# A change to a kernel

A Trainium2 kernel in Tile. Each change is traced through the code before it is run; then its result is given, and at the end why.

## The inputs

From the reference program:

~~~python
D_MODEL = 1024
BATCH = 1
SEQ = 1024
DEPTH = 1
CHUNK = 64
D_MIX = 2 * D_MODEL
SSD_WIDTH = D_MIX // 2
SSD_HEAD_DIM = 64
SSD_HEADS = SSD_WIDTH // SSD_HEAD_DIM
SSD_GROUPS = 2
SSD_STATE = 128
SSD_CONV = 4
SSD_XBC = SSD_WIDTH + 2 * SSD_GROUPS * SSD_STATE
ML_WIDTH = D_MIX - SSD_WIDTH
ML_HEADS = 8
ML_HEAD_DIM = ML_WIDTH // ML_HEADS
ML_CONV = 4
IN_COLS = (SSD_WIDTH + SSD_XBC + SSD_HEADS) + (4 * ML_WIDTH + 2 * ML_HEADS)
MOE_GROUPS = 4
EXPERTS_PER_GROUP = 8
N_EXPERTS = MOE_GROUPS * EXPERTS_PER_GROUP
TOP_K = 2
D_EXPERT = D_MODEL // 2
EPS = 1e-6
STAB_INIT = -1e30
HY_WIDTH = 512
HY_GROUPS = 8
HY_ORDER = 2
HY_EMB = 33
HY_BANDS = (HY_EMB - 1) // 2
HY_FILT_HIDDEN = 64
HY_FAST_DECAY = 0.3
HY_SLOW_DECAY = 1.5
HY_DECAY_TARGET = 1e-2
HY_MAX_DECAY = math.log(HY_DECAY_TARGET) / HY_FAST_DECAY
HY_MIN_DECAY = math.log(HY_DECAY_TARGET) / HY_SLOW_DECAY
HY_COLS = 3 * HY_WIDTH
RW_WIDTH = 512
RW_HEAD = 64
RW_HEADS = RW_WIDTH // RW_HEAD
RW_LORA_W = 64
def setup_inputs(seed=0):
    out = dict(first_inputs(seed))
    for name, value in second_inputs(seed + 1).items():
        if name != "x":
            out[name + "_2"] = value
    return out
def setup_inputs(seed=0):
    import zlib
    import numpy as np
    out = dict(_drawn_inputs(seed))
    spreads = {}
    factors = {'ssd_norm_w': 2.738,
     'ml_conv_b': 3.201,
     'ml_i_bias': 64.0,
     'ml_norm_w': 3.235,
     'router_g_b': 13.501,
     'router_e_b': 4.642,
     'rw_w2_2': 5.351,
     'rw_a0_2': 8.0,
     'rw_k_k_2': 25.177,
     'rw_k_a_2': 4.755,
     'rw_gn_w_2': 8.0,
     'rw_gn_b_2': 30.002,
     'ln1_b_2': 2.794,
     'ln2_b_2': 2.881,
     'norm2_w': 2.953,
     'hy_conv_b_2': 3.834,
     'hy_sin_freq_2': 3.174}
    for name, (base, spread) in spreads.items():
        noise = np.random.default_rng([zlib.crc32(name.encode()), seed]).standard_normal(out[name].shape)
        drawn = base * np.exp(spread * noise) if base else spread * noise
        out[name] = __import__('jax').numpy.asarray(drawn.astype(out[name].dtype))
    for name, factor in factors.items():
        out[name] = (out[name] * factor).astype(out[name].dtype)
    return out
~~~

## The kernel

This version passes the check below. Parts that the changes do not touch are left out, as marked.

~~~python
import math
from contextlib import ExitStack
import concourse.bass as bass
import concourse.tile as tile
from concourse import mybir
import concourse._compat as _compat
def _quiet(msg, *args, **kwargs):
    pass
_compat.warn_once_per_call_stack = _quiet
_compat.log.warn_once_per_call_stack = _quiet
try:
    bass.log.warn_once_per_call_stack = _quiet
# ... lines 13 to 21 left out
PSUM = bass.MemoryType.PSUM
DRAM = bass.MemoryType.DRAM
P = 128
D = 1024
L = 1024
# ... lines 27 to 36 left out
class Kern:
# ... lines 38 to 90 left out
    def split(self, h, l, raw, scale=None, eng=None):
# ... lines 92 to 106 left out
    def strassen(self, pg, fr, wr, p, load, operand, first, tok=False, nC=3, pool=()):
# ... lines 108 to 110 left out
        if tok:
            half = lambda x: x
# ... lines 113 to 115 left out
        else:
            half = lambda x: x.rearrange("p k (m c) -> p k m c", m=2)
# ... lines 118 to 169 left out
        for _ in range(3):
# ... lines 171 to 174 left out
    def rstd1(self, pool, var, eps, name, scale=1.0):
# ... lines 176 to 182 left out
        for _ in range(3):
# ... lines 184 to 194 left out
    def block1(self):
# ... lines 196 to 198 left out
        xs_d, z_d, v_d, o_d, y_d, yn_d = (dt_(n) for n in ("xs_d", "z_d", "v_d", "o_d", "y_d", "yn_d"))
# ... lines 200 to 211 left out
        with ExitStack() as cA:
            pst = cA.enter_context(tc.tile_pool(reuse_waits="tile", name="pst1", bufs=1, space=PSUM))
            pg = cA.enter_context(tc.tile_pool(reuse_waits="tile", name="pg", bufs=2, space=PSUM))
            with ExitStack() as cB:
                psm = cB.enter_context(tc.tile_pool(reuse_waits="tile", name="psm", bufs=1, space=PSUM))
                gm = self.ahead.enter_context(tc.tile_pool(reuse_waits="tile", name="gates2", bufs=1, side="right"))
                gt = gm.tile([P, GATES], F32, name="gates")
# ... lines 219 to 226 left out
                sp = cS.enter_context(tc.tile_pool(reuse_waits="tile", name="ssd", bufs=2, side="right"))
# ... lines 228 to 330 left out
    def in_1(self, w_in, xs_d, z_d, v_d, o_d, bc_d, q_d, k_d, g_d):
        nc, tc, I = self.nc, self.tc, self.I
        with ExitStack() as cB:
# ... lines 334 to 340 left out
            with tc.tile_pool(reuse_waits="tile", name="xload", bufs=1, side="right") as xp:
# ... lines 342 to 352 left out
                for g in ((0, 1), (2, 3), (4, 5, 6, 7)):
# ... lines 354 to 358 left out
                    for n, c in enumerate(g):
# ... lines 360 to 384 left out
            def products(c0, tok, first=False):
# ... lines 386 to 393 left out
                for blocks, Cs in self.strassen(pg, fr, wr, p, load, operand, first, tok, 4, (4, 5, 3)):
                    if later:
                        later.pop(0)()
                    yield blocks, Cs
            def tokmajor(c0, dst, gate=0, first=False):
                for _, Cs in products(c0, True, first):
                    pass
                for m, C in enumerate(Cs):
                    for j in range(2):
                        pending.append(lambda C=C[:, j], t0=j * 512 + m * 256, j=j: stored(C, j, dst[t0:t0 + 256], gate))
            def stored(C, j, dst, gate):
                if gate == 2:
                    nc.scalar.activation(C, C, AF.Tanh, scale=0.5)
                elif gate == 1:
                    th = us[:, j]
                    nc.scalar.activation(th, C, AF.Tanh, scale=0.5)
                    nc.vector.scalar_tensor_tensor(C, th, 1.0, C, op0=ALU.add, op1=ALU.mult)
                nc.scalar.dma_start(dst.rearrange("(t p) n -> p t n", p=P), C.rearrange("p (t n) -> p t n", t=2))
            tokmajor(0, z_d[:, :512], 1, True)
            us = xr.tile([P, 2, L], F32, name="u", tag="x12")
            with tc.tile_pool(reuse_waits="tile", name="conv", bufs=1, side="right") as tp:
                cw = tp.tile([P, 28, 4], F32, name="cw")
                cb = tp.tile([P, 28], F32, name="cb")
# ... lines 417 to 423 left out
                def conv_silu(x, ct):
                    u = us[:, ct % 2]
                    nc.scalar.activation(u, x, AF.Identity, bias=cb[:, ct:ct + 1], scale=cw[:, ct, 3:4])
                    for j in (1, 2, 3):
                        nc.vector.scalar_tensor_tensor(u[:, j:], x[:, :L - j], cw[:, ct, 3 - j:4 - j], u[:, j:],
                                                       op0=ALU.mult, op1=ALU.add)
                    nc.scalar.activation(x, u, AF.Tanh)
# ... lines 431 to 447 left out
                def chmajor(g):
                    for _, Cs in products(1024 + 512 * g if g < 3 else 2576 + 512 * (g - 3), False):
                        pass
                    for m, C in enumerate(Cs):
                        for i in range(2):
                            pending.append(lambda ct=g * 4 + m * 2 + i, x=C[:, i]: convolved(ct, x))
                tok = iter([(512, z_d[:, 512:], 1), (4624, v_d[:, :512]), (4624 + 512, v_d[:, 512:]),
                            (5648, o_d[:, :512], 2), (5648 + 512, o_d[:, 512:], 2)])
                def gates():
                    gt = p.tile([P, 2, L], F32, name="gt", tag="sC", bufs=4)
                    wg = us[:, 1, :256].rearrange("p (k c) -> p k c", c=32)
                    for o, c0 in ((0, 2560), (16, 6672)):
                        nc.sync.dma_start(wg[:, :, o:o + 16], w_in[:, c0:c0 + 16].rearrange("(k p) c -> p k c", p=P))
                    w = wr.tile([P, 2, 4, 256], F32R, name="sw")
                    wh, wl = (w[:, i, 0].rearrange("p (k c) -> p k c", c=32) for i in range(2))
                    self.split(wh, wl, wg)
                    graw = us[:32, 0]
                    for j, ops in enumerate((((1, 0), (2, 1)), ((5, 0), (1, 0), (3, 1)))):
                        ps = pg.tile([P, 512], F32, name="g", tag="g")
                        self.mm3(ps[:32], [(wh[:, i * 4 + k], wl[:, i * 4 + k], X[o][0][:, k], X[o][1][:, k])
                                           for o, i in ops for k in range(4)])
                        nc.scalar.copy(graw[:, j * 512:j * 512 + 512], ps[:32])
                    pt = psm.tile([P, NT, 32], F32, name="ptg", tag="s")
                    for c in range(NT):
                        nc.tensor.transpose(pt[:, c], graw[:, c * P:(c + 1) * P], self.ident[:32, :32])
                    flat = gt.rearrange("p a b -> p (a b)")
                    self.ssd_gates(self.carve(flat), self.carve(us[:, 1]), psm, pt)
                    nc.sync.dma_start(g_d, flat[:, :GATES])
                for g in range(7):
                    chmajor(g)
                    if g in (0, 1, 2, 4):
                        tokmajor(*next(tok))
                    if g == 5:
                        gates()
                tokmajor(*next(tok))
# ... lines 483 to 500 left out
        X = t2([NT, 24])
# ... lines 502 to 521 left out
        self.S = [None, None]
    def softplus(self, t, X, shape):
# ... lines 524 to 526 left out
        nc.scalar.activation(e, e, AF.Exp, scale=-1.0)
# ... lines 528 to 538 left out
        nc.vector.tensor_scalar(s, X, 0.0, None, op0=ALU.max)
        nc.vector.scalar_tensor_tensor(p, p, 2.0, s, op0=ALU.mult, op1=ALU.add)
        return p
    def ssd_chunk(self, sp, psm, c, bc_d, xs_d, z_d, y_d):
# ... lines 543 to 546 left out
        for g in range(2):
# ... lines 548 to 552 left out
            nc.sync.dma_start(z, z_d[tok, cs])
# ... lines 554 to 602 left out
            nc.scalar.activation(yf, yf, AF.Copy, scale=r)
            nc.sync.dma_start(y_d[tok, cs], yf)
    def mlstm_gates(self, gp, mgt, psm):
# ... lines 606 to 608 left out
        iT = t1([8, L], "iT")
        lT = t1([8, L], "lT")
# ... lines 611 to 639 left out
        for i, src in enumerate((a, inter, mt, wc)):
# ... lines 641 to 660 left out
    def mlstm_chunk(self, mp, psm, c, q_d, k_d, v_d, yn_d):
# ... lines 662 to 674 left out
        C = self.C
        Cn = mp.tile([P, 8, 129], F32, name="Cn") if c < NT - 1 else None
        for h0, n in ((0, 3), (3, 3), (6, 2)):
# ... lines 678 to 700 left out
            if Cn is not None:
# ... lines 702 to 705 left out
                for j in range(n):
                    nc.scalar.activation(kw[:, j], kt[:, j], AF.Copy, scale=self.mg[:, 3, c, h0 + j:h0 + j + 1])
# ... lines 708 to 731 left out
        for h in range(8):
            nc.scalar.activation(y[:, h], nd[:, h, :128], AF.Identity, bias=mb[:, h:h + 1], scale=den[:, h:h + 1])
# ... lines 734 to 746 left out
    def route(self, rq, rp, psm):
# ... lines 748 to 767 left out
        g = t1([P, 2, NT], "gate")
# ... lines 769 to 852 left out
    def expert(self, ep, psm, pst, pg, gi, gate, wg, wu, wd, next_raw):
        nc = self.nc
        X = ep.tile([P, D], F32, name="X")
        nc.gpsimd.memset(X, 0.0)
        nc.gpsimd.indirect_dma_start(out=X, out_offset=None, in_=self.h2_d,
                                     in_offset=bass.IndirectOffsetOnAxis(ap=gi, axis=0),
                                     bounds_check=L - 1, oob_is_err=False)
# ... lines 860 to 874 left out
        yield
        pgu = []
        for w in (wg, wu):
            ps = psm.tile([P, 512], F32, name="pgu", tag="s")
            for q in range(4):
                h, l = wload(w, q)
                for k in range(2):
                    for i, (a, b) in enumerate(((XTh, h), (XTh, l), (XTl, h))):
# ... lines 883 to 885 left out
            yield
        th = ep.tile([P, 512], F32, name="eth", bufs=1)
        nc.scalar.activation(th, pgu[0], AF.Tanh, scale=0.5)
# ... lines 889 to 896 left out
        yield
        py = pg.tile([P, D], F32, name="g", tag="g")
        for q in range(4):
            h, l = wload(wd, q, True)
            for half in range(2):
                sl = slice(half * 512, half * 512 + 512)
                for i, (a, b) in enumerate(((Hh, h), (Hh, l), (Hl, h))):
                    nc.tensor.matmul(py[:, sl], a[:, q], b[:, sl], start=q == 0 and i == 0, stop=q == 3 and i == 2)
        Y = ep.tile([P, D], F32, name="Y", bufs=1)
        nc.scalar.activation(Y, py, AF.Copy, scale=gate)
        nc.gpsimd.indirect_dma_start(out=self.x1_d, out_offset=bass.IndirectOffsetOnAxis(ap=gi, axis=0),
                                     in_=Y, in_offset=None, bounds_check=L - 1, oob_is_err=False,
                                     compute_op=ALU.add)
        yield
    def moe(self):
# ... lines 912 to 914 left out
        with ExitStack() as cD:
# ... lines 916 to 927 left out
            def next_raw(_):
# ... lines 929 to 939 left out
            def start(e):
                x = self.expert(ep, psm, pst, pg, self.idx[:, e:e + 1], self.gcol[:, e:e + 1],
                                *(w[e] for w in W), next_raw)
                next(x)
                return x
            for e in range(32):
                if e == 8:
                    ring, turn = own, 0
                    self.ahead.close()
                    cF = self.fill_pools = ExitStack()
# ... lines 950 to 953 left out
                if e >= 8:
                    next(fill, None)
# ... lines 956 to 958 left out
                next(now)
                if e:
                    next(last)
                next(now)
                if e:
                    next(last)
                last, now = now, ahead
            next(last)
            next(last)
            n = nc.values_load(self.nov[0:1, self.NOV:], min_val=0, max_val=self.NOV,
                               skip_runtime_bounds_check_because=why)
            with tc.If(n > 0):
                with tc.For_i(0, n, 1) as i:
# ... lines 972 to 995 left out
                    for _ in self.expert(ep, psm, pst, pg, ix, gc,
                                         *(w[bass.ds(e, 1)].rearrange("o k c -> (o k) c") for w in W), next_over):
                        pass
        self.dump("h2", self.h2_d)
    def combine(self, xh, xl):
        nc, tc, I = self.nc, self.tc, self.I
        with ExitStack() as c0:
# ... lines 1003 to 1026 left out
    def transpose_split(self, psm, x, xh, xl, c, tag="s"):
# ... lines 1028 to 1034 left out
    def hyena_filters(self, psm, p, w):
# ... lines 1036 to 1039 left out
        feats = w.tile([33, L], F32, name="feats", tag="hA", bufs=1)
        nc.sync.dma_start(feats, T["c_feats"])
        fw = [p.tile([n, 64], F32, name=f"fw{i}") for i, n in enumerate((33, 64, 64))]
# ... lines 1043 to 1057 left out
        for i in range(3):
            a = w.tile([64, L], F32, name="fa", tag="HR", bufs=1)
            n = w.tile([64, L], F32, name="fn", tag="HS", bufs=1)
            for half in range(2):
                sl = slice(half * 512, half * 512 + 512)
# ... lines 1063 to 1071 left out
            h = w.tile([64, L], F32, name="fh", tag="hA", bufs=1)
            nc.scalar.activation(h, a, AF.Sin)
            yield
# ... lines 1075 to 1078 left out
        for o in range(2):
            for half in range(2):
                ch = slice(half * 256, half * 256 + 256)
# ... lines 1082 to 1087 left out
                for b in range(8):
                    win = w.tile([P, 256], F32, name="win")
                    nc.scalar.activation(win, delt[:, ch], AF.Exp, scale=tcol[:, b:b + 1])
# ... lines 1091 to 1103 left out
                    if b % 2:
                        yield
                for kb in range(2):
                    HR = w.tile([P, 4, 256], F32, name="HR", bufs=1)
                    ab, ch_ = self.dft(psm, w, Fh, Fl, sp, kb, "C")
                    _, d = self.dft(psm, w, Fh, Fl, sp, kb, "S", (1,))
# ... lines 1110 to 1114 left out
                    yield
# ... lines 1116 to 1118 left out
                for kb in range(2):
                    HS = w.tile([P, 4, 256], F32, name="HS", bufs=1)
                    ef, gd = self.dft(psm, w, Fh, Fl, sp, kb, "S")
                    _, h_ = self.dft(psm, w, Fh, Fl, sp, kb, "C", (1,))
# ... lines 1123 to 1127 left out
                    yield
# ... lines 1129 to 1140 left out
    def dft(self, psm, w, Fh, Fl, z, kb, kind, rs=(0, 1)):
# ... lines 1142 to 1147 left out
        for up in (0, 2):
            ps = psm.tile([P, n, 256], F32, name="dps", tag="s")
            for i, r in enumerate(rs):
# ... lines 1151 to 1160 left out
    def block2(self, load_x2):
# ... lines 1162 to 1164 left out
        x1_t = dt_([2, P, 4, 512], "hx1_t")
        x2_T = dt_([512, L], "hx2_T")
        tg_d = dt_([2048, L], "tg_d")
        S = {n: dt_(sh, n) for n, sh in (
            ("X", [2, 16, P, 8, P]), ("SC", [2, 16, P, 4, 2 * P]),
            ("NA", [2, 64, 16, 8, 64]), ("H", [4, P, 32, 32]), ("HT", [4, P, 32, 32]),
            ("vt", [L, 512]), ("rkv", [4, 512, L]), ("bv", [512, L]), ("g", [512, L]),
            ("ytok", [2, L, 512]), ("yr", [512, L]))}
        rp = self.b2p = self.stack.enter_context(tc.tile_pool(reuse_waits="tile", name="b2", bufs=1))
        self.WS = rp.tile([64, 2, 8, 16], F32, name="WS")
        with ExitStack() as cA:
            hp = cA.enter_context(tc.tile_pool(reuse_waits="tile", name="x2T", bufs=1))
            xh = hp.tile([P, 8, L], F32R, name="x2h")
            xl = hp.tile([P, 8, L], F32R, name="x2l")
            load_x2(xh, xl)
            for _ in self.fill:
                pass
            self.fill_pools.close()
            wp = cA.enter_context(tc.tile_pool(reuse_waits="tile", name="w2", bufs=2))
            tp = cA.enter_context(tc.tile_pool(reuse_waits="tile", name="cv2", bufs=2))
            pg = cA.enter_context(tc.tile_pool(reuse_waits="tile", name="pg4", bufs=3, space=PSUM))
            w_in = I["w_in_2"][0]
            cT = ExitStack()
            pst = cT.enter_context(tc.tile_pool(reuse_waits="tile", name="pst", bufs=1, space=PSUM))
            cp_ = ExitStack()
            psm = cp_.enter_context(tc.tile_pool(reuse_waits="tile", name="psm4", bufs=2, space=PSUM))
            ri = cp_.enter_context(tc.tile_pool(reuse_waits="tile", name="rwi", bufs=1))
            rk = cp_.enter_context(tc.tile_pool(reuse_waits="tile", name="rwk", bufs=1))
# ... lines 1193 to 1201 left out
            def proj(c0):
                raw = wp.tile([P, 8, P], F32, name="raw2", bufs=2)
                nc.scalar.dma_start(raw, w_in[:, c0:c0 + P].rearrange("(k p) c -> p k c", p=P))
                wh = wp.tile([P, 8, P], F32R, name="wh2")
                wl = wp.tile([P, 8, P], F32R, name="wl2")
                self.split(wh, wl, raw)
                for sl in (slice(0, 512), slice(512, L)):
                    ps = pg.tile([P, 512], F32, name="g", tag="g")
                    self.mm3(ps, [(wh[:, k], wl[:, k], xh[:, k, sl], xl[:, k, sl]) for k in range(8)])
                    yield sl, ps
            def mix3(i):
                dst = tp.tile([P, L], F32, name="cv")
                ed = tp.tile([P, 1], F32, name="edge")
                add = nc.vector.scalar_tensor_tensor
                before, this, after = (ct[:, i, n:n + 1] for n in range(3))
                for sl, ps in proj(i * P if i < 12 else 1536 + (i - 12) * P):
                    a, b = sl.start, sl.stop
                    nc.scalar.activation(dst[:, sl], ps, AF.Identity, bias=ct[:, i, 3:4], scale=this)
# ... lines 1220 to 1227 left out
            self.rwkv_prep(rk, ri, tp, psm, pst, mix3, S)
            cp_.close()
            cTab = ExitStack()
            tab2 = cTab.enter_context(tc.tile_pool(reuse_waits="tile", name="tab2", bufs=1, side="right"))
            cTab1 = ExitStack()
            tab1 = cTab1.enter_context(tc.tile_pool(reuse_waits="tile", name="tab1", bufs=1, side="right"))
            for i in range(12):
                cv = mix3(i)
                if i >= 8:
                    nc.scalar.dma_start(x2_T[(i - 8) * P:(i - 7) * P], cv)
                    continue
                for mb in range(2):
                    pt = pst.tile([P, 4, P], F32, name="pt")
                    for r in range(4):
                        nc.tensor.transpose(pt[:, r], cv[:, mb * 512:mb * 512 + 512].rearrange(
                            "p (m r) -> p r m", r=4)[:, r], self.ident)
                    ev = tp.tile([P, 4, P], F32, name="cev", bufs=1)
                    nc.scalar.copy(ev, pt)
                    nc.scalar.dma_start((v_t if i < 4 else x1_t)[mb][:, :, (i % 4) * P:(i % 4 + 1) * P], ev)
            cT.close()
            c1 = ExitStack()
            psr = c1.enter_context(tc.tile_pool(reuse_waits="tile", name="psr", bufs=1, space=PSUM, side="right"))
            rc = c1.enter_context(tc.tile_pool(reuse_waits="tile", name="rwc", bufs=2, side="right"))
            FG = [pool.tile([P, 2, 4, 2, 256], F32, name=n + "f") for pool, n in ((tab1, "c_dft"), (tab2, "c_idft"))]
            for t, n in zip(FG, ("c_dft", "c_idft")):
                for b in range(2):
                    nc.sync.dma_start(t[:, b], self.const_in[n][:, b])
            self.SV, self.chain_y = [], []
            for d in range(2):
# ... lines 1257 to 1269 stand in the diff
            c2.callback(cTab1.close)
            cH = c2.enter_context(ExitStack())
            psm = cH.enter_context(tc.tile_pool(reuse_waits="tile", name="psh", bufs=3, space=PSUM))
            hyp = cH.enter_context(tc.tile_pool(reuse_waits="tile", name="hyp", bufs=2))
            hyw = cH.enter_context(tc.tile_pool(reuse_waits="tile", name="hyw", bufs=2))
            cN = c2.enter_context(ExitStack())
            psn = cN.enter_context(tc.tile_pool(reuse_waits="tile", name="psn", bufs=1, space=PSUM))
            yt = cN.enter_context(tc.tile_pool(reuse_waits="tile", name="ynt", bufs=1))
# ... lines 1278 to 1284 stand in the diff
                if c >= 10 and c % 2 == 0:
                    next(norm)
                    next(norm)
            c1.close()
            next(norm)
# ... lines 1290 to 1295 stand in the diff
            cH.close()
            cTab.close()
            self.block2_out(S["yr"], m_d, tg_d)
    def rwkv_prep(self, rk, ri, tp, psm, pst, mix3, S):
        nc, I = self.nc, self.I
        col = lambda name, ap, n=4: self._cols(rk, name, ap, n)
        w0 = rk.tile([P, 2, 4], F32, name="w0")
        a0 = rk.tile([P, 2, 4], F32, name="a0")
        w2 = rk.tile([P, 512], F32, name="rw2")
        a2 = rk.tile([P, 512], F32, name="ra2")
        for d in range(2):
# ... lines 1307 to 1330 left out
        for d, (at, ra, sk, rk_) in enumerate((((jm[up], ALU.is_gt), (jm[up], ALU.is_ge), (jm[dn], ALU.is_gt), (jm[dn], ALU.is_ge)),
# ... lines 1332 to 1343 left out
        tw = rk.tile([P, L], F32, name="tw")
        wa = rk.tile([P, L], F32, name="wa")
        nc.scalar.activation(tw, mix3(12 + 12), AF.Tanh)
        nc.gpsimd.tensor_copy(wa, mix3(12 + 13))
        gd = mix3(12 + 14)
        nc.scalar.activation(gd, gd, AF.Tanh, scale=0.5)
        nc.vector.tensor_scalar(gd, gd, 0.5, 0.5, op0=ALU.mult, op1=ALU.add)
        for j in range(4):
            for half in range(2):
                sl = slice(half * 512, half * 512 + 512)
                ps = psm.tile([P, 512], F32, name="gps", tag="s")
                nc.tensor.matmul(ps, g2[:, j * P:(j + 1) * P], gd[:, sl], start=True, stop=True)
                ev = tp.tile([P, 512], F32, name="cev", bufs=1)
# ... lines 1357 to 1361 left out
        def normalised(k, j):
            kk = rk.tile([P, L], F32, name="kkn")
            nc.vector.tensor_scalar(kk, k, kkw[:, j:j + 1], None, op0=ALU.mult)
            pn = pst.tile([P, 8, 2], F32, name="pn", tag="pt")
            for half in range(2):
                sq = tp.tile([P, 512], F32, name="sq", tag="cev", bufs=1)
                nc.scalar.activation(sq, kk[:, half * 512:half * 512 + 512], AF.Square)
                for t in range(4):
                    nc.tensor.matmul(pn[:, half * 4 + t], sq[:, t * P:(t + 1) * P], sel, start=True, stop=True)
# ... lines 1371 to 1373 left out
            for half in range(2):
                sl = slice(half * 512, half * 512 + 512)
                pr = pst.tile([2, 4, P], F32, name="pr", tag="pt")
                for t in range(4):
                    nc.tensor.transpose(pr[:, t], rs[:, half * 4 + t], self.ident)
                rr_ = tp.tile([2, 512], F32, name="rsr", tag="cev", bufs=1)
# ... lines 1380 to 1384 left out
        def inputs(j):
            js = slice(j * P, (j + 1) * P)
            for i in (1, 0, 2):
                cv = mix3(12 + 4 * i + j)
                nc.scalar.dma_start(S["rkv"][i, js], cv)
                if i == 1:
                    normalised(cv, j)
            for q in range(2):
                pt = pst.tile([P, 4, P], F32, name="pt", tag="pt")
                for t in range(4):
                    nc.tensor.transpose(pt[:, t], cv[:, (q * 4 + t) * P:(q * 4 + t + 1) * P], self.ident)
                ev = tp.tile([P, 4, P], F32, name="cev", bufs=1)
                nc.scalar.copy(ev, pt)
                nc.scalar.dma_start(S["vt"][q * 512:q * 512 + 512, js].rearrange("(t p) n -> p t n", p=P), ev)
        def unit(j, hf, d):
# ... lines 1400 to 1405 left out
            if d == 0:
                self._rows = [rk.tile([P, 512], F32, name=n, bufs=2) for n in ("rr", "rkk", "rv", "kk", "kds")]
                for t, i in zip((3, 1, 0, 2), (3, 1, 0, 2)):
# ... lines 1409 to 1414 left out
            nc.scalar.activation(E, ps, AF.Tanh, bias=w0[:, d, j:j + 1], scale=0.5)
# ... lines 1416 to 1418 left out
            nc.scalar.activation(A, ps, AF.Tanh, bias=a0[:, d, j:j + 1], scale=0.5)
# ... lines 1420 to 1426 left out
            nc.scalar.activation(cw, cw, AF.Exp, scale=-1.0)
# ... lines 1428 to 1456 left out
            yield
            for q in range(2):
                SC = rk.tile([P, 4, 6, 64], F32, name="SC", bufs=2)
                qs = slice(hf * 8 + q * 4, hf * 8 + q * 4 + 4)
                for h in range(2):
# ... lines 1462 to 1466 left out
                    nc.vector.tensor_tensor(SC[:, :, 1:6:4] if h else SC[:, :, 0:4:3], ps,
# ... lines 1468 to 1471 left out
                nc.scalar.copy(SC[:, :, 2:5:2], pt.rearrange("p c (h n) -> p c h n", h=2))
                nc.sync.dma_start(S["SC"][d, qs, :, j].rearrange("c p n -> p c n"),
                                  SC[:, :, 2:].rearrange("p c a n -> p c (a n)"))
                nc.sync.dma_start(S["NA"][d, :, qs, j * 2:j * 2 + 2].rearrange("i c h t -> i c (h t)"),
                                  SC[0:64, :, :2].rearrange("i c h t -> i c (h t)"))
                for h in range(2):
                    nc.sync.dma_start(S["X"][d, qs, 64:, j * 2 + h, :64].rearrange("c i t -> i c t"),
                                      SC[64:128, :, h])
# ... lines 1480 to 1485 left out
            yield
        before, invs = None, [self.rwkv_inv(ri, psm, j, S) for j in range(4)]
        for n in range(16):
# ... lines 1489 to 1492 left out
            next(u)
            if before:
                next(before)
            before = u
            for lag in (4, 7, 8):
                if n >= lag and (n - lag) % 4 == 0:
                    next(invs[(n - lag) // 4])
        next(before)
        for inv in invs:
            for _ in inv:
                pass
# ... lines 1504 to 1516 left out
    def rwkv_inv(self, rk, psm, j, S):
# ... lines 1518 to 1541 left out
        yield
        ri, ro = slice(0, 32), slice(32, 64)
        for d in range(2):
# ... lines 1545 to 1565 left out
            yield
    def rwkv_step(self, rc, psr, step, S):
        nc = self.nc
        lo, hi = slice(0, 64), slice(64, 128)
        cc = (step, 15 - step)
        T = []
        for d, c in enumerate(cc):
            SA = rc.tile([P, 8, P], F32, name="cSA", bufs=4)
            nc.sync.dma_start(SA, S["X"][d, c])
            UV = rc.tile([P, 8, 64], F32, name="cUV", bufs=3)
            UV_src = S["vt"][c * 64:c * 64 + 64].rearrange("p (h n) -> p h n", h=8)
            nc.sync.dma_start(UV[hi], UV_src)
            SC = rc.tile([P, 8, P], F32, name="cSC", bufs=4)
            nc.sync.dma_start(SC, S["SC"][d, c].rearrange("p j (h n) -> p (j h) n", h=2))
            nc.sync.dma_start(self.SV[d][hi], UV_src)
            T.append((SA, SC, UV, self.SV[d]))
        X = []
        for SA, SC, UV, SV in T:
            xp = psr.tile([P, 8, 64], F32, name="cxp", tag="x", bufs=2)
            for h in range(8):
# ... lines 1586 to 1592 stand in the diff
                nc.tensor.matmul(up[:, h], SA[hi, h, 64:], x[hi, h], start=True, stop=True)
            nc.scalar.copy(UV[lo], up)
        for d, (SA, SC, UV, SV) in enumerate(T):
            if step < 15:
                sp = psr.tile([64, 8, 64], F32, name="csp", tag="s", bufs=1)
                for h in range(8):
                    nc.tensor.matmul(sp[:, h], SC[:, h, :64], UV[:, h], start=True, stop=True)
                SVn = rc.tile([P, 8, 64], F32, name=f"cSV{d}", bufs=3)
                nc.vector.tensor_tensor(SVn[lo], sp, SV[lo], op=ALU.add)
# ... lines 1602 to 1614 stand in the diff
                nc.tensor.matmul(yp[:, h], SC[:, h, 64:], UV[:, h], start=False, stop=True)
# ... lines 1616 to 1622 stand in the diff
            zt = hyp.tile([P, 8, 256], F32, name="zt")
# ... lines 1624 to 1633 stand in the diff
        Q = nc.gpsimd.tensor_tensor
        ch = slice(half * 256, half * 256 + 256)
        def dft(kb, cs):
            ks = slice(kb * P, (kb + 1) * P)
            pss = []
            for up in (0, 2):
                ps = psm.tile([P, 2, 256], F32, name="dps", tag="h")
                for r in range(2):
                    for mb in range(2):
                        nc.tensor.matmul(ps[:, r], F[:, mb, r + up, cs, ks], zt[:, mb * 4 + r + up],
                                         start=mb == 0, stop=mb == 1)
                pss.append(ps)
            t = [hyw.tile([P, 2, 256], F32, name=f"dev{i}", bufs=1) for i in range(2)]
            for i in range(2):
                nc.scalar.copy(t[i], pss[i])
            a = hyw.tile([P, 2, 256], F32, name=f"da{cs}", bufs=1)
            b = hyw.tile([P, 2, 256], F32, name=f"db{cs}", bufs=1)
# ... lines 1651 to 1656 stand in the diff
            nc.scalar.dma_start(HR, self.hr_d[o, kb][:, :, ch])
            HS = hyw.tile([P, 4, 256], F32, name="hHS")
            nc.scalar.dma_start(HS, self.hs_d[o, kb][:, :, ch])
            ab, ch_ = dft(kb, 0)
            yield
            ef, gd = dft(kb, 1)
            ZR = hyw.tile([P, 4, 256], F32, name="ZR")
            ZS = hyw.tile([P, 4, 256], F32, name="ZS")
            V(ZR[:, 0], ab[:, 0], ab[:, 1], op=ALU.add)
            Q(ZR[:, 1], ab[:, 0], ab[:, 1], op=ALU.subtract)
            V(ZR[:, 2], ch_[:, 0], gd[:, 1], op=ALU.add)
# ... lines 1668 to 1672 left out
            PR = hyw.tile([P, 4, 256], F32, name="PR", bufs=1)
            PS = hyw.tile([P, 4, 256], F32, name="PS", bufs=1)
# ... lines 1675 to 1684 left out
                Q(d2[:, :, 1], s2[:, :, 0], s2[:, :, 1], op=ALU.subtract)
            A, B, Cc, Dd = (ZR[:, i] for i in range(4))
            E_, F_, G_, H_ = (ZS[:, i] for i in range(4))
            U = UV[:, kb]
            V(U[:, 0], A, Cc, op=ALU.add)
            Q(U[:, 2], A, Cc, op=ALU.subtract)
            V(U[:, 1], B, G_, op=ALU.add)
            Q(U[:, 3], B, G_, op=ALU.subtract)
            V(U[:, 4], F_, H_, op=ALU.subtract)
            Q(U[:, 6], F_, H_, op=ALU.add)
            V(U[:, 5], E_, Dd, op=ALU.add)
# ... lines 1696 to 1702 stand in the diff
                nc.scalar.dma_start(x1, x1_t[mb][:, :, ch])
                for r2 in range(2):
                    ps = psm.tile([P, 2, 256], F32, name="ips", tag="h")
                    for i in range(2):
                        r = r2 * 2 + i
                        for n, (kb, cs) in enumerate(((0, 0), (0, 1), (1, 0), (1, 1))):
                            nc.tensor.matmul(ps[:, i], G[:, kb, r, cs, ms], UV[:, kb, cs * 4 + r],
                                             start=n == 0, stop=n == 3)
                    V(zt[:, mb * 4 + r2 * 2:mb * 4 + r2 * 2 + 2], x1[:, r2 * 2:r2 * 2 + 2], ps, op=ALU.mult)
                    yield
        else:
            for t in range(2):
                cht = half * 2 + t
                x2 = hyw.tile([P, 256, 4], F32, name="hx2", tag="hx")
                nc.scalar.dma_start(x2, x2_T[cht * P:(cht + 1) * P].rearrange("p (m r) -> p m r", r=4))
                cs_ = slice(t * P, t * P + P)
                for r2 in range(2):
                    ps = psm.tile([P, 2, 256], F32, name="ips", tag="h")
                    for i in range(2):
                        r = r2 * 2 + i
                        for n, (kb, cs) in enumerate(((0, 0), (0, 1), (1, 0), (1, 1))):
                            nc.tensor.matmul(ps[:, i], UV[:, kb, cs * 4 + r, cs_], G[:, kb, r, cs],
# ... lines 1725 to 1736 stand in the diff
        for q in range(2):
            nc.vector.bn_stats(bs[:, q], x[:, q * 512:q * 512 + 512])
        mv = p.tile([P, 2], F32, name=name + "mv")
        nc.vector.bn_aggr(mv, bs)
        r = self.rstd1(p, mv[:, 1:2], eps, name + "r")
        nc.vector.scalar_tensor_tensor(x, x, mv[:, 0:1], w, op0=ALU.subtract, op1=ALU.mult)
        if pool:
            nc.scalar.activation(x, x, AF.Copy, scale=r)
            nc.gpsimd.tensor_tensor(x, x, b, op=ALU.add)
        else:
            nc.vector.scalar_tensor_tensor(x, x, r, b, op0=ALU.mult, op1=ALU.add)
    def rwkv_norm(self, psn, p, S):
# ... lines 1749 to 1751 left out
        yield
        for t in (3, 4, 2, 5, 1, 6, 0, 7):
# ... lines 1754 to 1772 left out
            for h in range(8):
                nc.scalar.activation(y3[:, h], y3[:, h], AF.Identity, bias=nb[:, h:h + 1], scale=r[:, h:h + 1])
# ... lines 1775 to 1778 left out
            for j in range(4):
                nc.scalar.activation(yt[:, j], pt[:, j], AF.Identity, bias=gnb[:, j:j + 1], scale=gnw[:, j:j + 1])
# ... lines 1781 to 1785 left out
            yield
    def gated_projection(self, p, psm, w, ah, al, g_d, c):
# ... lines 1788 to 1793 left out
        for hf in range(2):
# ... lines 1795 to 1800 left out
            yield sl, tg
    def rwkv_out(self, yr_d, tg_d):
        nc, tc = self.nc, self.tc
        m_d = self.dp.tile([D, L], F32, name="m_d")
        with ExitStack() as c0:
            psm = c0.enter_context(tc.tile_pool(reuse_waits="tile", name="psm5", bufs=2, space=PSUM, side="right"))
            p = c0.enter_context(tc.tile_pool(reuse_waits="tile", name="out1", bufs=2, side="right"))
            yh = p.tile([P, 4, L], F32R, name="yrh", bufs=1)
            yl = p.tile([P, 4, L], F32R, name="yrl", bufs=1)
            for j in range(4):
                y = p.tile([P, L], F32, name="yr", bufs=1)
                nc.sync.dma_start(y, yr_d[j * P:(j + 1) * P])
                self.split(yh[:, j], yl[:, j], y)
            for c in range(8):
                for sl, t in self.gated_projection(p, psm, self.I["w_hy_out_2"][0], yh, yl, tg_d, c):
                    nc.sync.dma_start(m_d[c * P:(c + 1) * P, sl], t)
        return m_d
    def block2_out(self, z_d, m_d, tg_d):
        nc, tc, I = self.nc, self.tc, self.I
        x3_d = self.dp.tile([L, D], F32, name="x3_d")
        with ExitStack() as c0:
            cM = c0.enter_context(ExitStack())
            mxp = cM.enter_context(tc.tile_pool(reuse_waits="tile", name="mixT", bufs=1))
            mh, ml = zip(*([mxp.tile([P, 8, 512], F32R, name=f"m{n}{i}") for n in "hl"] for i in range(2)))
            cW = c0.enter_context(ExitStack())
            wop = cW.enter_context(tc.tile_pool(reuse_waits="tile", name="wo3", bufs=1, side="right"))
            with ExitStack() as c3:
                psm = c3.enter_context(tc.tile_pool(reuse_waits="tile", name="psm6", bufs=4, space=PSUM))
                p = c3.enter_context(tc.tile_pool(reuse_waits="tile", name="out2", bufs=2))
                zh = p.tile([P, 4, L], F32R, name="zh", bufs=1)
                zl = p.tile([P, 4, L], F32R, name="zl", bufs=1)
                for cc in range(4):
                    zr = p.tile([P, L], F32, name="zr")
                    nc.scalar.dma_start(zr, z_d[cc * P:(cc + 1) * P])
                    self.split(zh[:, cc], zl[:, cc], zr)
                for c in range(8):
                    for sl, t in self.gated_projection(p, psm, I["w_rw_out_2"][0], zh, zl, tg_d[1024:], c):
# ... lines 1838 to 1852 left out
            cF = c0.enter_context(ExitStack())
# ... lines 1854 to 1858 left out
            with ExitStack() as c3:
# ... lines 1860 to 1864 left out
                for c in range(NT):
# ... lines 1866 to 1869 left out
                    for hf in range(2):
                        sl = slice(hf * 512, hf * 512 + 512)
                        ps = pg.tile([P, 512], F32, name="wps", tag="g")
                        self.mm3(ps, [(mh[j][:, k, cj], ml[j][:, k, cj], wh[:, sl], wl[:, sl])
                                      for k, (wh, wl) in enumerate(wos)])
# ... lines 1875 to 1882 left out
                    if c == 3:
                        xh = mxp.tile([P, 8, 512], F32R, name="xh", tag="mh0")
                        xl = mxp.tile([P, 8, 512], F32R, name="xl", tag="ml0")
                        for i, x in enumerate((B11, B21)):
# ... lines 1887 to 1895 left out
            cW.close()
            h_d = self.ffn_hidden(cF, pg, mxp, xr, fr, X, {7: T3, 5: B12, 6: B11, 4: B21, 3: B22})
            cF.close()
            cM.close()
            self.ffn_down(pg, h_d, x3_d)
    def ffn_hidden(self, cF, pg, mxp, xr, fr, X, raw_x):
        nc, tc, I = self.nc, self.tc, self.I
        h_d = self.dp.tile([FF, L], F32, name="h_d")
# ... lines 1904 to 1916 left out
        for f in range(FF // 256):
            fs = slice(f * 256, f * 256 + 256)
            def load(pool):
                raw = pool.tile([P, 8, 512], F32, name="sraw")
                for i, n in enumerate(("gate", "up")):
# ... lines 1922 to 1924 left out
            for blocks, Cs in self.strassen(pg, fr, wr, p, load, operand, f == 0):
                for i, j in blocks:
                    g, u = (C[:, i, j * 512:j * 512 + 512] for C in Cs)
                    th = p.tile([P, 512], F32, name="fth")
                    nc.scalar.activation(th, g, AF.Tanh, scale=0.5)
# ... lines 1930 to 1933 left out
    def ffn_down(self, pg, h_d, x3_d):
# ... lines 1935 to 1937 left out
        S = 3
        with ExitStack() as c0:
# ... lines 1940 to 1943 left out
            r2 = c0.enter_context(tc.tile_pool(reuse_waits="tile", name="draw2", bufs=1))
            rp = lambda nm: r1 if nm in ("A00", "B00", "A10", "B10") else r2
            acc = {i: ap.tile([P, 4, 512], F32, name=f"acc{i}") for i in range(1, 8)}
            z = lambda dt=F32R: zp.tile([P, S, 512], dt, name="z")
            for n in range(3):
# ... lines 1949 to 1957 left out
                for op in (1, 2, 7, 5, 6, 4, 3):
                    if op == 7:
                        S2, T2 = (r2.tile([P, S, 512], F32, name=nm) for nm in ("S2", "T2"))
# ... lines 1961 to 2005 left out
            l2w = r2.tile([P, D], F32, name="l2w")
            nc.sync.dma_start(l2w, row_bcast(I["ln2_w_2"][0], D))
            l2b = r2.tile([P, D], F32, name="l2b")
            nc.sync.dma_start(l2b, row_bcast(I["ln2_b_2"][0], D))
            for t in range(4):
# ... lines 2011 to 2021 left out
                for i, cc in enumerate(((a[2], a[6]), (a[4], a[7]))):
                    c = i * 4 + t
                    x = zp.tile([P, D], F32, name="z") if t == 3 else p.tile([P, D], F32, name="dx", bufs=3)
                    for j in range(2):
                        sl = slice(j * 512, j * 512 + 512)
                        ps = pg.tile([P, 512], F32, name="g", tag="g")
                        self.mm3(ps, [(ah[:, i, t * P:t * P + P], al[:, i, t * P:t * P + P], bh[:, j], bl[:, j])
                                      for (ah, al), (bh, bl) in zip(A, B)])
# ... lines 2030 to 2032 left out
def shape_constants():
# ... lines 2034 to 2038 left out
    cs = np.stack([np.cos(ang), np.sin(ang)], axis=2)
# ... lines 2040 to 2052 left out
def kernel(**inputs):
    import numpy as np
    import concourse.bacc as bacc
    from concourse.bass_utils import run_bass_kernel_spmd
# ... lines 2057 to 2062 left out
    out = nc.dram_tensor("out", (1, L, D), F32, kind="ExternalOutput").ap()
# ... lines 2064 to 2067 left out
~~~

## The check

Each version is built for the chip and then run in the instruction-level simulator with its race detector on. The run must end, and the outputs must be finite and agree with the reference within bounds. A version can fail by a data race, a semaphore race, a deadlock, NaN or inf, wrong values, a read of memory that it has not written, or a refusal by the build. The simulator fills memory that was never written with NaN and refuses most reads of bytes that still belong to an earlier tile. Tile gives a tile its slot at its first write; tiles of one tag take their slots in the order in which the code first writes them, while other ready work may be reordered; a deadlock over slots is found when the kernel is built. The race detector takes semaphore waits and drains, with what follows from them, as order. Queue order serves between TensorE's matmuls and transposes, except in the row-tile case below; on another engine it does not order a compute instruction's write after an earlier compute instruction's read, whatever the distance. It also counts as data races, when nothing orders them, two engines on one PSUM bank and 32-partition quadrant, reads included; two matmuls from different row tiles of one tiling mode into one bank and quadrant; and two Pool instructions in which different Q7 cores both read or both write the same 16 partitions, the cores being counted from each operand's start partition. A wait on an engine's compute instruction covers its earlier compute instructions. Most reads of SBUF or PSUM bytes last written under another tensor's name are refused, padding included.

## Change 1, to the kernel above

~~~diff
--- before.py
+++ after.py
@@ -1257,13 +1257,26 @@
                 sv = rc.tile([P, 8, 64], F32, name=f"cSV{d}", bufs=3)
                 nc.vector.memset(sv[0:64], 0.0)
                 self.SV.append(sv)
-            for i in range(16):
-                t = tp.tile([P, L], F32, name="tgt", tag="cv")
-                for sl, ps in proj(3456 + i * P):
-                    nc.scalar.activation(t[:, sl], ps, AF.Tanh, scale=0.5)
-                nc.scalar.dma_start(tg_d[i * P:(i + 1) * P], t)
-                if i in (4, 6, 8, 10, 12, 14):
-                    self.rwkv_step(rc, psr, (4, 6, 8, 10, 12, 14).index(i), S)
+            def gates(n):
+                for i in range(n):
+                    t = tp.tile([P, L], F32, name="tgt", tag="cv")
+                    for sl, ps in proj(3456 + i * P):
+                        nc.scalar.activation(t[:, sl], ps, AF.Tanh, scale=0.5)
+                        if sl.stop == L:
+                            nc.scalar.dma_start(tg_d[i * P:(i + 1) * P], t)
+                        yield
+            gate = gates(16)
+            for _ in range(2 * 8):
+                next(gate)
+            order = self.stack.enter_context(ExitStack())
+            order.enter_context(tc.manual_schedule(engines={mybir.EngineType.PE}))
+            STEPS = (2,2,2,2,2,2,2,2,)
+            for c, n in enumerate(STEPS):
+                self.rwkv_step(rc, psr, c, S)
+                for _ in range(n):
+                    next(gate)
+            for _ in gate:
+                pass
         z_d = dt_([512, L], "hz_d")
         with ExitStack() as c2:
             c2.callback(cTab.close)
@@ -1278,7 +1291,7 @@
             norm = self.rwkv_norm(psn, yt, S)
             next(norm)
             mixer = self.hyena_mixer(FG, psm, hyp, hyw, v_t, x1_t, x2_T, z_d)
-            for c, n in zip(range(6, 16), [2, 2, 2, 2, 2, 2, 3, 3, 3, 3]):
+            for c, n in zip(range(len(STEPS), 16), (2,2,2,2,2,2,4,4,)):
                 self.rwkv_step(rc, psr, c, S)
                 for _ in range(n):
                     next(mixer)
@@ -1290,6 +1303,7 @@
             next(norm)
             for _ in mixer:
                 pass
+            order.close()
             cTab1.close()
             m_d = self.rwkv_out(z_d, tg_d)
             cN.close()
@@ -1586,7 +1600,8 @@
                 nc.tensor.matmul(xp[hi, h], SA[:, h, :64], SV[:, h], start=True, stop=True)
             X.append(rc.tile([P, 8, 64], F32, name="cX", bufs=3))
             nc.scalar.activation(X[-1][hi], xp[hi], AF.Copy, scale=-1.0)
-        self.chain_out(rc, psr, S)
+        ys = self.chain_y
+        self.chain_out(rc, psr, S, ys[:1])
         for (SA, SC, UV, SV), x in zip(T, X):
             up = psr.tile([64, 8, 64], F32, name="cup", tag="x", bufs=2)
             for h in range(8):
@@ -1602,13 +1617,15 @@
                 nc.vector.tensor_tensor(SVn[lo], SVn[lo], self.WS[:, d, :, cc[d]:cc[d] + 1].to_broadcast([64, 8, 64]),
                                         op=ALU.mult)
                 self.SV[d] = SVn
+            if d == 0:
+                self.chain_out(rc, psr, S, ys[1:])
         self.chain_y = [(d, cc[d], *t, X[d]) for d, t in enumerate(T)]
         if step == 15:
-            self.chain_out(rc, psr, S)
-    def chain_out(self, rc, psr, S):
+            self.chain_out(rc, psr, S, self.chain_y)
+    def chain_out(self, rc, psr, S, ys):
         nc = self.nc
         lo = slice(0, 64)
-        for d, c, SA, SC, UV, SV, X in self.chain_y:
+        for d, c, SA, SC, UV, SV, X in ys:
             yp = psr.tile([64, 8, 64], F32, name="cyp", tag="y", bufs=1)
             for h in range(8):
                 nc.tensor.matmul(yp[:, h], SA[lo, h, 64:P], SV[lo, h], start=True, stop=False)
@@ -1616,7 +1633,6 @@
             Y = X[lo].rearrange("p h n -> p (h n)")
             nc.scalar.copy(Y, yp.rearrange("p h n -> p (h n)"))
             nc.scalar.dma_start(S["ytok"][d, c * 64:c * 64 + 64], Y)
-        self.chain_y = []
     def hyena_mixer(self, FG, psm, hyp, hyw, v_t, x1_t, x2_T, z_d):
         zs = []
         for half in range(2):
@@ -1624,10 +1640,12 @@
             for b in range(2):
                 self.nc.scalar.dma_start(zt[:, b * 4:b * 4 + 4], v_t[b][:, :, half * 256:half * 256 + 256])
             zs.append(zt)
-        for o in range(2):
-            for half in range(2):
-                zs[half] = yield from self.hyena(o, half, zs[half], psm, hyp, hyw, FG, x1_t, x2_T, z_d)
-    def hyena(self, o, half, zt, psm, hyp, hyw, FG, x1_t, x2_T, z_d):
+        a, b = ([self.hyena(o, half, zs, psm, hyp, hyw, FG, x1_t, x2_T, z_d) for half in range(2)] for o in range(2))
+        for gen in (a[0], a[1], a[0], b[0], a[1], b[1], b[0], b[1]):
+            for _ in range(4):
+                next(gen)
+                yield
+    def hyena(self, o, half, zs, psm, hyp, hyw, FG, x1_t, x2_T, z_d):
         nc = self.nc
         F, G = FG
         V = nc.vector.tensor_tensor
@@ -1651,6 +1669,7 @@
             V(a, t[0], t[1], op=ALU.add)
             Q(b, t[0], t[1], op=ALU.subtract)
             return a, b
+        zt = zs[half]
         UV = hyp.tile([P, 2, 8, 256], F32, name="UV")
         for kb in range(2):
             HR = hyw.tile([P, 4, 256], F32, name="hHR", bufs=1)
@@ -1696,7 +1715,7 @@
             Q(U[:, 7], E_, Dd, op=ALU.subtract)
             yield
         if o == 0:
-            zt = hyp.tile([P, 8, 256], F32, name="zt")
+            zt = zs[half] = hyp.tile([P, 8, 256], F32, name="zt")
             for mb in range(2):
                 ms = slice(mb * P, mb * P + P)
                 x1 = hyw.tile([P, 4, 256], F32, name="hx")
@@ -1725,12 +1744,13 @@
                                              start=n == 0, stop=n == 3)
                     xv = x2[:, :, r2 * 2:r2 * 2 + 2].rearrange("p m r -> p r m")
                     V(xv, xv, ps, op=ALU.mult)
-                    yield
+                    if r2 == 0:
+                        yield
                 x2f = x2.rearrange("p m r -> p (m r)")
                 if "z_hy" in self.dbg:
                     nc.scalar.dma_start(self.dbg["z_hy"][cht * P:(cht + 1) * P], x2f)
                 nc.scalar.dma_start(z_d[cht * P:(cht + 1) * P], x2f)
-        return zt
+                yield
     def layer_norm_rows(self, p, x, w, b, name, eps=1e-5, pool=False):
         nc = self.nc
         bs = p.tile([P, 2, 6], F32, name=name + "bs")
~~~

### Trace

1. Inventory in diff order.
 - `block2`: the 16-trip gate loop becomes generator `gates` (tag `cv`, PSUM tag `g`, DRAM `tg_d`). PE goes under `tc.manual_schedule` from there on, and `STEPS` runs recurrence steps 0 to 7.
 - Later loop: steps 8 to 15 with mixer counts (2,2,2,2,2,2,4,4). `order.close()` follows the mixer.
 - `rwkv_step`: `chain_out` is split into `ys[:1]` after the xp matmuls and `ys[1:]` after the d=0 state update (PSUM tags `x`, `s`, `y`; SBUF `cSA`, `cSC`, `cUV`, `cX`, `cSV0/1`).
 - `chain_out` takes a list, and the clearing line is gone.
 - `hyena_mixer`: eight runs of four yields. `hyena` takes the list `zs` (tags `zt`, `UV`, `hx`), and a yield moves in the o=1 branch.

2. Gate counts. `gates(16)` yields once per half, so 32 times. `for _ in range(2 * 8)` takes 16, which is i=0..7 complete. `STEPS` takes 8·2 = 16, which is i=8..15. `for _ in gate` then only ends the generator. On the last half, `if sl.stop == L` is true for `slice(512, L)`, so the store of `t` is issued before the yield and reads both written halves. Everything is issued before `cA` closes `wp`, `tp` and `pg`. Nothing is lost.

3. Recurrence coverage. `enumerate(STEPS)` gives c=0..7 and `range(len(STEPS), 16)` gives 8..15, zipped with eight counts, so `zip` cuts no step. Step 0 has `ys = []` from `self.SV, self.chain_y = [], []`, so both slices are empty. At step s, `ys` is the list from s-1; entry 0 goes after xp and entry 1 under `if d == 0`, which is outside `if step < 15`. Step 15 therefore still emits step 14, then `self.chain_out(rc, psr, S, self.chain_y)` emits its own two. Without the clear, is anything emitted twice? Each step replaces `self.chain_y`, and no call follows step 15. Each output is issued once.

4. Norm order. At c=10 two `next(norm)` process t=3 and t=4, rows of chunks 6..9. Direction 0 needs steps 6..9; direction 1 has chunk 15-step, so chunk 6 is step 9. Step 9's outputs are both issued during step 10, before `next(norm)`. At c=12, t=2 and 5 need up to step 11; at c=14, t=1 and 6 need up to step 13. The last two (0 and 7) follow step 15. The DRAM `ytok` writes precede the reads in the code.

5. Does fixed PE order close a slot cycle? PE order in a step is xp0, xp1, yp(prev d0), up0, up1, sp0, yp(prev d1), sp1.
 - `cUV`, bufs=3: step 0 holds u0, u1; step 1 writes u2, and u3 needs u0's slot, released by yp(prev d0), which now stands behind xp1. xp1 reads `SA` and `SV`, not u3. Its `SV[hi]` comes from `nc.sync.dma_start(self.SV[d][hi], UV_src)`, coded after u3's load on the same queue. Could that load block it? It is a different tag whose slot was taken by the `memset` or `SVn[lo]`, so it is ready work and may go ahead of the unready u3. xp1 then runs, then yp(prev d0), then u3. First users of u3 are the `UV[lo]` copy and sp1, later on PE. Then u4 reuses u1, released by yp(prev d1) in step 1. No cycle.

6. `cX`, bufs=3: x3 (step 1, d=1) needs x0's slot, released by the store of Y for prev d0. The Y copy is coded after x3's activation, but ACT is not in the `engines` set. yp(prev d0) on PE needs only xp1's matmuls ahead of it, not xp1's evacuation, and tag `y`'s single slot, whose former owner is evacuated by an ACT copy of an earlier step. So yp, Y copy, store, x3 activation proceed. up0 takes xp0's `x` slot after x2; up1 takes xp1's slot after x3. It closes with x4 reusing x1, released at the end of step 1.

7. Other recurrence slots. `cSA` and `cSC`, bufs=4: two steps fit, and step s+1 waits on entries of s-1 emitted in step s. `cSV1`, bufs=3: at step s the live ones are s-1, s and the new s+1, and yp(prev d1) comes before sp1 anyway. `cSV0` has s-1 released before sp0. Tag `s`, bufs=1: sp0 is read by the `SVn[lo]` add before sp1. yp now lies between sp0 and sp1, in another bank since `[64, 8, 64]` fp32 is 2 KiB, one whole bank. The accumulate pair on `yp[:, h]` is unaltered; sp0's `start=True` clears bits only in its own bank, as the Trainium skill's PSUM page states for the zero region.

8. Mixer counts. One `hyena` yields twice per kb, so 4 in the spectral phase. o=0 then has mb 2 × r2 2 = 4. o=1 yields at `r2 == 0` and after the `z_d` store, per t: 4. Each generator is named twice in the tuple, 8 advances, so `next(gen)` never raises StopIteration. After the eighth advance of o=1 the final `z_d` store is already issued, since `yield` now follows it; for o=0 nothing follows the last V. The mixer yields 32; the loop takes 12+8 = 20 and `for _ in mixer` takes 12.

9. Data between generators. Order: a0 spectral, a1 spectral, a0 inverse, b0 spectral, a1 inverse, b1 spectral, b0 inverse, b1 inverse. `zt = zs[half]` runs on the first advance; b0 starts after a0's inverse has set `zs[0]` and filled all eight rows (mb 0,1 × r2 0,1). b1 likewise follows a1's inverse. The argument list passes `zs` itself, so the update is seen. `dft` closes over `zt`, which is rebound only after its last call.

10. Mixer slots. `zt`, bufs=2: initial z0, z1; a0's new tile takes z0's slot, whose last readers are a0's dfts, earlier on PE; a1's takes z1's. `UV`, bufs=2: a0 and a1 both live, which fits; b0 takes a0's after a0's inverse, already issued; b1 takes a1's after a1's inverse. `hx`, bufs=2, and the bufs=1 tiles (`hHR`, `PR`, `PS`, `dev`, `da`, `db`) live only within one four-yield run, so interleaving does not extend them. PSUM `h`, bufs=3, has two held per dft and ACT evacuates them. No first write waits on a later PE instruction.

11. Scope and space. `order` opens inside `cA` and closes after the mixer; PSUM stays 4 (`psr`) + 3 (`psh`) + 1 (`psn`) = 8 banks, and before that 4 + 3 (`pg4`). No tile grows. `psh`'s first matmuls wait for gate evacuation, earlier in the code. `F` is in `tab1`, read by b1's dfts before `cTab1.close()`; `G` in `tab2` closes later. `manual_schedule` itself is not defined in the printed lines; its arguments use the imported `mybir`.

12. Weighing. No fault is certain. The riskiest access is the `cUV` and `cX` reuse under fixed PE order, closed by xp1 reading only `SA` and `SV` and by `self.chain_out(rc, psr, S, ys[:1])` standing ahead of every PE user of the waiting tiles. What remains is the builder's handling of the manual PE order, where a deadlock would be the failure. The forecast is a pass.

Verdict before the run: it passes the check (chance of passing: 80 in 100).

### Result

The version passed the check.

## Why change 1 passed

A near version produced NaN or inf:

~~~text
NonfiniteError: hz_d_23723 has 131072 nan elements, 100%
~~~

From that version to this one:

~~~diff
--- before.py
+++ after.py
@@ -1745,10 +1745,11 @@
                     xv = x2[:, :, r2 * 2:r2 * 2 + 2].rearrange("p m r -> p r m")
                     V(xv, xv, ps, op=ALU.mult)
-                    yield
+                    if r2 == 0:
+                        yield
                 x2f = x2.rearrange("p m r -> p (m r)")
                 if "z_hy" in self.dbg:
                     nc.scalar.dma_start(self.dbg["z_hy"][cht * P:(cht + 1) * P], x2f)
                 nc.scalar.dma_start(z_d[cht * P:(cht + 1) * P], x2f)
-        yield
+                yield
     def layer_norm_rows(self, p, x, w, b, name, eps=1e-5, pool=False):
         nc = self.nc
~~~

The easiest place to break is the end of `hyena` for o=1. `hyena_mixer` now names each generator twice and does `for _ in range(4): next(gen)`, so each gets exactly eight advances and is then dropped. Code after the eighth yield never runs.

The spectral part takes four yields. In the o=1 branch this version has `if r2 == 0: yield`, and a second `yield` after `nc.scalar.dma_start(z_d[cht * P:(cht + 1) * P], x2f)`, so two per t and four in all. The eighth yield stands behind the last store.

The near version yielded after each `V(xv, xv, ps, op=ALU.mult)`, plus once at the end of `hyena`: 4 + 4 + 1 = 9. The eighth advance stopped before the t=1 store, and the ninth was never requested. For each half that store is missing, so rows 128 to 255 and 384 to 511 of `hz_d` stay unwritten.

The message counts 131072 elements, which is 128 × 1024, all NaN. That fits the load `yr_d[j * P:(j + 1) * P]` in `rwkv_out`, called as `self.rwkv_out(z_d, tg_d)`, likely at j=1. The deciding rule comes from the code: a generator runs only as far as it is advanced. That unwritten memory reads as NaN is stated in the check.

On a chip. No chip run of this version is shown, and a pass in the simulator leaves that open.

The trace in hindsight. The forecast was right. Step 8 decided it: it counted eight advances per generator and saw that "the final `z_d` store is already issued, since `yield` now follows it", which is the point the near version's message exposes. 

Step 12 ranked the `cUV` and `cX` reuse as the riskiest access, while the near failure lies at step 8's yield. Step 5 rested on the builder letting the `SV[hi]` load go ahead of the unready `cUV` load, and step 11 left `manual_schedule` open. The pass shows that the build found no slot cycle under the fixed PE order; it does not show which order the builder chose.

To carry over. When a generator loop is replaced by a fixed number of `next` calls, count the yields on each branch and check that the last store stands before the last yield that is reached.
